# A change to a kernel

A Trainium2 kernel in Tile. Each change is traced through the code before it is run; then its result is given, and at the end why.

## The inputs

From the reference program:

~~~python
D_MODEL = 1024
BATCH = 1
SEQ = 256
DEPTH = 2
HEAD_DIM = 64
MIX_HEADS = 12
MIX_WIDTH = MIX_HEADS * HEAD_DIM
MEM_HEADS = 4
MEM_WIDTH = MEM_HEADS * HEAD_DIM
MEM_LEN = 256
CONV_WIDTH = 3
ROPE_DIM = HEAD_DIM // 4
ROPE_THETA = 500000.0
MOBA_BLOCK = 256
MOBA_TOPK = 3
MOBA_Q_CHUNK = 16
D_FF = 2816
N_EXPERTS = 8
TOP_K = 2
LN_EPS = 1e-5
N_A_LAYERS = DEPTH // 2
N_B_LAYERS = DEPTH - N_A_LAYERS
N_DENSE = (DEPTH + 1) // 2
N_MOE = DEPTH // 2
DEEPNORM_ALPHA = float((2 * DEPTH) ** 0.25)
DEEPNORM_BETA = float((8 * DEPTH) ** -0.25)
ATTN_SCALE = HEAD_DIM ** -0.5
kernel_name = 'hybrid_shortconv_moba_yoco_deepnorm_moe'
_drawn_inputs = setup_inputs
def setup_inputs(seed: int = 0) -> dict:
    key = jax.random.key(seed)
    ks = jax.random.split(key, 20)
    f32 = jnp.float32
    def nrm(k, shape, scale):
        return jax.random.normal(k, shape, f32) * scale
    x = nrm(ks[0], (BATCH, SEQ, D_MODEL), 1.0)
    mem = nrm(ks[1], (BATCH, MEM_LEN, D_MODEL), 1.0)
    offset = jax.random.randint(ks[2], (BATCH, 1), 0, 1024, dtype=jnp.int32)
    positions = offset + jnp.arange(SEQ, dtype=jnp.int32)[None, :]
    w_in_a = nrm(ks[3], (N_A_LAYERS, D_MODEL, 3 * MIX_WIDTH + MEM_WIDTH), D_MODEL ** -0.5)
    conv_a = nrm(ks[4], (N_A_LAYERS, CONV_WIDTH, MIX_WIDTH), CONV_WIDTH ** -0.5)
    w_q_b = nrm(ks[5], (N_B_LAYERS, D_MODEL, MIX_WIDTH + MEM_WIDTH), D_MODEL ** -0.5)
    w_kv_shared = nrm(ks[6], (D_MODEL, 2 * MIX_WIDTH), D_MODEL ** -0.5)
    w_mem_kv = nrm(ks[7], (DEPTH, D_MODEL, 2 * MEM_WIDTH), D_MODEL ** -0.5)
    w_o = nrm(ks[8], (DEPTH, MIX_WIDTH + MEM_WIDTH, D_MODEL), (MIX_WIDTH + MEM_WIDTH) ** -0.5 * DEEPNORM_BETA)
    ln1_g = 1.0 + nrm(ks[9], (DEPTH, D_MODEL), 0.02)
    ln1_b = nrm(ks[10], (DEPTH, D_MODEL), 0.02)
    ln2_g = 1.0 + nrm(ks[11], (DEPTH, D_MODEL), 0.02)
    ln2_b = nrm(ks[12], (DEPTH, D_MODEL), 0.02)
    w_gu_dense = nrm(ks[13], (N_DENSE, D_MODEL, 2 * D_FF), D_MODEL ** -0.5)
    w_down_dense = nrm(ks[14], (N_DENSE, D_FF, D_MODEL), D_FF ** -0.5 * DEEPNORM_BETA)
    w_router = nrm(ks[15], (N_MOE, D_MODEL, N_EXPERTS), D_MODEL ** -0.5)
    w_gu_moe = nrm(ks[16], (N_MOE, N_EXPERTS, D_MODEL, 2 * D_FF), D_MODEL ** -0.5)
    w_down_moe = nrm(ks[17], (N_MOE, N_EXPERTS, D_FF, D_MODEL), D_FF ** -0.5 * DEEPNORM_BETA)
    return {'x': x, 'mem': mem, 'positions': positions, 'w_in_a': w_in_a, 'conv_a': conv_a,
            'w_q_b': w_q_b, 'w_kv_shared': w_kv_shared, 'w_mem_kv': w_mem_kv, 'w_o': w_o,
            'ln1_g': ln1_g, 'ln1_b': ln1_b, 'ln2_g': ln2_g, 'ln2_b': ln2_b,
            'w_gu_dense': w_gu_dense, 'w_down_dense': w_down_dense, 'w_router': w_router,
            'w_gu_moe': w_gu_moe, 'w_down_moe': w_down_moe}
def setup_inputs(seed=0):
    import zlib
    import numpy as np
    out = dict(_drawn_inputs(seed))
    spreads = {}
    factors = {}
    for name, (base, spread) in spreads.items():
        noise = np.random.default_rng([zlib.crc32(name.encode()), seed]).standard_normal(out[name].shape)
        drawn = base * np.exp(spread * noise) if base else spread * noise
        out[name] = jnp.asarray(drawn.astype(out[name].dtype))
    for name, factor in factors.items():
        out[name] = (out[name] * factor).astype(out[name].dtype)
    return out
~~~

## The kernel

This version passes the check below. Parts that the changes do not touch are left out, as marked.

~~~python
from contextlib import ExitStack, contextmanager
import numpy as np
import concourse.bacc as _bacc
import concourse.bass as bass
import concourse.tile as tile
from concourse import mybir
from concourse._compat import with_exitstack
from concourse.bass_utils import run_bass_kernel_spmd
from concourse.masks import make_identity
F32 = mybir.dt.float32
F32R = mybir.dt.float32r
BF16 = mybir.dt.bfloat16
I32 = mybir.dt.int32
AF = mybir.ActivationFunctionType
OP = mybir.AluOpType
AX = mybir.AxisListType
P = 128
D = 1024
KT = 8
S = 256
TB = 2
HD = 64
MIX = 768
MEMW = 256
DFF = 2816
NF = DFF // P
NE = 8
HALF = 64
CAP = 96
PARTS = 3
PC = 2048
ALPHA = float(4 ** 0.25)
EPS = 1e-5
SCALE = 0.125
OFF = 1000.0
INV_FREQ = (1.0, 0.1939227432012558, 0.03760603070259094, 0.007292664609849453, 0.0014142135623842478,
            0.00027424818836152554, 5.3182957344688475e-05, 1.0313385246263351e-05)
@with_exitstack
def trunk_kernel(ctx: ExitStack, tc: tile.TileContext, x, mem, positions, w_in_a, conv_a, w_q_b,
# ... lines 40 to 42 left out
    pool = lambda n, **k: tc.tile_pool(name=n, bufs=1, **k)
    const = ctx.enter_context(pool("const"))
    ring = ctx.enter_context(pool("ring"))
    res = ctx.enter_context(pool("res"))
    small = ctx.enter_context(pool("small"))
    psum = ctx.enter_context(pool("psum", space=bass.MemoryType.PSUM))
    ctx.enter_context(tc.manual_schedule())
    def banks(n=2):
        return [psum.tile([P, 512], F32, name="pa", tag="pa", bufs=4) for _ in range(n)]
    def bank():
        return psum.tile([P, 512], F32, name="pb", tag="pb", bufs=4)
    def mm(o, l, r, start, stop=True):
        nc.tensor.matmul(o, l, r, start=start, stop=stop, skip_group_check=True)
    class Stream:
        def __init__(self):
            self.specs, self.parts, self.raw = [], {}, {}
            self.pools, self.split_pools, self.home = [], [], {}
            self.n_dma = self.n_hi = self.n_lo = self.n_got = self.n_done = 0
            self.held = False
            self.spare, self.lag = 0, 1
            self.n_split = 0
        def add(self, *specs):
            self.specs += specs
        def slots(self, pool, tag, bufs):
            self.pools.append([pool, tag, bufs, 0])
            return self.pools[-1]
        def split_slots(self, pool, tag, bufs):
            self.split_pools.append([pool, tag, bufs, 0, bufs])
            return self.split_pools[-1]
        def retire(self, p):
            p[2] = 0
        def drop(self, p):
            assert p[2] == p[3] == 0
        def load(self, limit=None):
            while self.n_dma < min(len(self.specs), limit or len(self.specs)):
                free = [p for p in self.pools if p[3] < p[2]]
                if not free:
                    return
                p = free[0]
                p[3] += 1
                src, dims = self.specs[self.n_dma]
                n = int(np.prod(dims))
                raw = p[0].tile([P, PC], F32, name="raw", tag=p[1], bufs=p[2])
                if len(dims) == 3 and dims[0] == 1:
                    nc.sync.dma_start(raw[:, :n].rearrange("p (b c) -> p b c", b=dims[1]), src[:, 0])
                elif len(dims) == 3:
                    v = raw[:, :n].rearrange("p (a b c) -> p a b c", a=dims[0], b=dims[1])
                    for s in range(dims[1]):
                        nc.sync.dma_start(v[:, :, s], src[:, :, s])
                else:
                    nc.sync.dma_start(raw[:, :n].rearrange("p (a b) -> p a b", a=dims[0]), src)
                self.raw[self.n_dma] = (raw, n, p)
                self.n_dma += 1
        def more(self):
            return self.n_hi < min(self.n_dma, self.n_split) and any(p[3] < p[2] for p in self.split_pools)
        def high(self):
            raw, n, _ = self.raw[self.n_hi]
            p = [p for p in self.split_pools if p[3] < p[2]][0]
            p[3] += 1
            self.home[self.n_hi] = p
            hi = p[0].tile([P, PC], F32R, name="hi", tag="hi" + p[1], bufs=p[2])
            nc.scalar.copy(hi[:, :n], raw[:, :n])
            self.parts[self.n_hi] = [hi[:, :n].rearrange("p (a b) -> p a b", a=self.specs[self.n_hi][1][0])]
            self.n_hi += 1
        def low(self):
            raw, n, p = self.raw.pop(self.n_lo)
            q = self.home[self.n_lo]
            lo = q[0].tile([P, PC], F32R, name="lo", tag="lo" + q[1], bufs=q[4])
            hi = self.parts[self.n_lo][0]
            v = lo[:, :n].rearrange("p (a b) -> p a b", a=hi.shape[1])
            (nc.gpsimd if self.spare > 0 else nc.vector).tensor_sub(
                v, raw[:, :n].rearrange("p (a b) -> p a b", a=hi.shape[1]), hi)
            self.spare -= 1
            self.parts[self.n_lo].append(v)
            self.n_lo += 1
            p[3] -= 1
            self.load()
        def pump(self):
            while not self.held:
                more = self.more()
                if more:
                    self.high()
                if self.n_lo < self.n_hi - (self.lag if self.n_hi < self.n_split else 0):
                    self.low()
                elif not more:
                    return
        def highs(self):
            while self.more():
                self.high()
        def step(self):
            if self.more():
                self.high()
                self.low()
        def lows(self):
            while self.n_lo < self.n_hi:
                self.low()
        def get(self, n=1):
            got = []
            for _ in range(n):
                while self.n_hi <= self.n_got:
                    self.high()
                while self.n_lo <= self.n_got:
                    self.low()
                got.append(self.parts.pop(self.n_got))
                self.n_got += 1
            return got
        def done(self):
            self.home.pop(self.n_done)[3] -= 1
            self.n_done += 1
            self.pump()
        def whole(self):
            assert self.n_got >= self.n_split and self.n_got < self.n_dma
            raw, n, _ = self.raw[self.n_got]
            self.n_got += 1
            return raw[:, :n].rearrange("p (a b) -> p a b", a=self.specs[self.n_got - 1][1][0])
        def passed(self):
            self.raw.pop(self.n_done)[2][3] -= 1
            self.n_done += 1
            self.load()
        @contextmanager
        def hold(self):
            self.held = True
            yield
            self.held = False
            self.pump()
    RAW, RAW2, MORE, SPLIT = 3, 4, 1, 3
    st = Stream()
    st.split_slots(ring, "", SPLIT)
    st.slots(ring, "raw", RAW)
    def rows(w):
        return w.rearrange("(k p) c -> p k c", p=P)
    def split(hi, lo, src):
        nc.scalar.copy(hi, src)
        nc.vector.tensor_sub(lo, src, hi)
    identf = const.tile([P, P], F32, name="identf")
    make_identity(nc, identf)
# ... lines 179 to 182 left out
    xh = act.tile([P, KT, S], F32R, name="xh", tag="xh")
    xl = act.tile([P, KT, S], F32R, name="xl", tag="xl")
    def trans_split(src, hi, lo, tb, halves=(0, 1)):
        for h in halves:
            pt = bank()
            for i in range(4):
                nc.tensor.transpose(pt[:, i * P:(i + 1) * P], src[:, (4 * h + i) * P:(4 * h + i + 1) * P],
                                    identf)
            ptv = pt.rearrange("p (a b) -> p a b", a=4)
            split(hi[:, 4 * h:4 * h + 4, tb * P:(tb + 1) * P], lo[:, 4 * h:4 * h + 4, tb * P:(tb + 1) * P], ptv)
    def last(gen, tasks=(), every=1):
        tasks, v = list(tasks), None
        for i, v in enumerate(gen):
            if i % every == every - 1 and tasks:
                t = tasks.pop(0)
                if t:
                    t()
        for t in tasks:
            if t:
                t()
        return v
# ... lines 204 to 206 left out
        for _ in range(n):
# ... lines 208 to 219 left out
    def prod_ts(dst, piece, ah, al, kt0=0, first=True, done=True, late=False, outer=False):
# ... lines 221 to 225 left out
        dst = list(enumerate(dst))
        for part in [[d] for d in dst] if outer else [dst]:
            start = first
            for i, term in enumerate(terms):
                for k, a, w in term:
                    for j, d in part:
                        mm(d, a(kt0 + k), w[:, k, j * 512:j * 512 + d.shape[-1]], start=start)
                    start = False
                if i + 1 < len(terms):
                    yield
        if done:
            st.done()
        yield
    def rsqrt(v, n):
        z = small.tile([P, n], F32, name="rs_z", tag="rs_z", bufs=2)
        i = small.tile([P, n], I32, name="rs_i", tag="rs_i", bufs=2)
        u = small.tile([P, n], F32, name="rs_u", tag="rs_u", bufs=2)
        nc.vector.tensor_scalar(i, v.bitcast(I32), 1, None, op0=OP.logical_shift_right)
        nc.vector.tensor_scalar(z.bitcast(I32), i, -1.0, float(0x5f3759df), op0=OP.mult, op1=OP.add)
        c = 1.0
        for _ in range(3):
            if n == 1:
                nc.vector.scalar_tensor_tensor(u, z, v, z, op0=OP.mult, op1=OP.mult)
            else:
                nc.vector.tensor_tensor(u, z, v, op=OP.mult)
                nc.vector.tensor_tensor(u, u, z, op=OP.mult)
            nc.vector.scalar_tensor_tensor(z, u, 3.0 / (c * c), z, op0=OP.subtract, op1=OP.mult)
            c = -0.5 * c ** 3
        nc.vector.tensor_scalar(z, z, c, None, op0=OP.mult)
        return z
    def ln_vectors(pool, g, b, tag="ln_gb", **k):
        t = pool.tile([P, 2, D], F32, name="ln_gb", tag=tag, **k)
        for i, v in enumerate((g, b)):
            nc.sync.dma_start(t[:, i], bass.AP(tensor=v.tensor, offset=v.offset, ap=[[0, P], [1, D]]))
        return t
    def ln_sums(dst, old, add):
        stats = small.tile([P, 2, 6], F32, name="ln_st", tag="ln_st", bufs=2)
        for h in range(2):
            sl = slice(h * 512, (h + 1) * 512)
            if add is not None:
                nc.vector.scalar_tensor_tensor(dst[:, sl], old[:, sl], ALPHA, add[h], op0=OP.mult, op1=OP.add)
            nc.vector.bn_stats(stats[:, h], dst[:, sl])
        return stats
    def ln_scale(mv, n):
        v = small.tile([P, n], F32, name="ln_v", tag="ln_v", bufs=2)
        nc.vector.tensor_scalar(v, mv[:, :, 1], EPS, None, op0=OP.add)
        return rsqrt(v, n)
    def ln_apply(dst, sl, mean, z, gb):
        nc.vector.scalar_tensor_tensor(dst[:, sl], dst[:, sl], mean, gb[:, 0, sl], op0=OP.subtract, op1=OP.mult)
        nc.vector.scalar_tensor_tensor(dst[:, sl], dst[:, sl], z, gb[:, 1, sl], op0=OP.mult, op1=OP.add)
    def ln_apply_gpsimd(dst, sl, mean, z, gb):
        nc.gpsimd.tensor_scalar(dst[:, sl], dst[:, sl], mean, z, op0=OP.subtract, op1=OP.mult)
        nc.gpsimd.tensor_mul(dst[:, sl], dst[:, sl], gb[:, 0, sl])
        nc.gpsimd.tensor_add(dst[:, sl], dst[:, sl], gb[:, 1, sl])
    def layer_norm(dst, old, add, gb, mid=None):
        mv = small.tile([P, 1, 2], F32, name="ln_mv", tag="ln_mv", bufs=2)
        stats = ln_sums(dst, old, add)
        if mid:
            mid()
        nc.vector.bn_aggr(mv[:, 0], stats)
        z = ln_scale(mv, 1)
        for h in range(2):
            ln_apply(dst, slice(h * 512, (h + 1) * 512), mv[:, 0, 0:1], z, gb)
    class Unit:
        def __init__(self, pool, q, k, v, causal, oh, ol):
            self.pool, self.q, self.k, self.v, self.causal, self.oh, self.ol = pool, q, k, v, causal, oh, ol
        def scores(self):
            mx = small.tile([P, 2, 2], F32, name="sm_m", tag="sm_m", bufs=2)
            sm = small.tile([P, 2, 2], F32, name="sm_s", tag="sm_s", bufs=2)
            self.p = []
            ps = []
            for qb in range(2):
                nk = P * (qb + 1) if self.causal else S
                s = bank()[:, :2 * nk].rearrange("p (h k) -> p h k", h=2)
                mm(s, self.q[:, qb * P:(qb + 1) * P], self.k[:, :, :nk], start=True)
                if self.causal:
                    mm(s[:, :, nk - P:nk], identb, maskb[:, None, :].to_broadcast([P, 2, P]), start=False)
                nc.vector.tensor_reduce(mx[:, qb], s, axis=AX.X, op=OP.max)
                ps.append((s, nk))
            nc.vector.tensor_scalar(mx, mx, -SCALE, None, op0=OP.mult)
            for qb, (s, nk) in enumerate(ps):
                p = self.pool.tile([P, 2, S], F32, name="prob", tag="prob", bufs=4)
                for h in range(2):
                    nc.scalar.activation(p[:, h, :nk], s[:, h], AF.Exp, bias=mx[:, qb, h:h + 1], scale=SCALE,
                                         accum_out=sm[:, qb, h:h + 1])
# ... lines 311 to 315 left out
        def transp(self):
            self.pt = []
            for h in range(2):
# ... lines 319 to 325 left out
                t = self.pool.tile([P, 2, S], F32, name="probT", tag="probT", bufs=4)
                tf = t.rearrange("p k q -> p (k q)")
                e = nc.scalar.copy if h == 0 else nc.vector.tensor_copy
                if self.causal:
                    e(t[:, 0], ps[:, 0:S])
                    e(t[:, 1, P:], ps[:, S + P:])
                else:
                    e(tf, ps)
                self.pt.append(t)
        def values(self):
            ps = bank()
            for kb in range(2):
                q0 = kb * P if self.causal else 0
                for h in range(2):
                    mm(ps[h * HD:(h + 1) * HD, q0:S], self.v[kb][:, h * HD:(h + 1) * HD],
                       self.pt[h][:, kb, q0:], start=(kb == 0))
            split(self.oh, self.ol, ps[:, :S])
    def cols(w, c0, n, ks=None):
        out, k = [], 0
        for q in ks or [PC // n] * (KT * n // PC):
            out.append((w[:, k:k + q, c0:c0 + n], (q, n)))
            k += q
        return out
    W_O_ORDER = ((0, 2, 6, 4), (6, 0, 2, 4))
    def wo_specs(l):
        return [(rows(w_o[l])[:, k:k + 2], (2, D)) for k in W_O_ORDER[l]]
# ... lines 352 to 354 left out
    NG = NF // 2
    TAIL = 3
# ... lines 357 to 361 left out
    def up_specs(g):
        return [(wg[:, 4 * i:4 * i + 4, :, g * 256:(g + 1) * 256], (4, 2, 256)) for i in range(2)]
    def down_spec(g):
        return (wd[:, 2 * g:2 * g + 2], (2, D))
# ... lines 366 to 373 left out
    CH = [[(0, 2), (2, 8), (10, 8), (18, 4)]] + [[(0, 8), (8, 8), (16, 6)]] * (NE - 1)
    wgu = [w_gu_moe[0, e].rearrange("(k p) (s f) -> p k s f", p=P, s=2) for e in range(NE)]
    wdn = [rows(w_down_moe[0, e]) for e in range(NE)]
    STEPS = [(e, c) for e in range(NE) for c in range(len(CH[e]))]
    def expert_up(e, c):
        f0, nf = CH[e][c]
        w, step = nf * P, PC // (2 * nf * P)
        return [(wgu[e][:, k:k + step, :, f0 * P:f0 * P + w], (step, 2, w)) for k in range(0, KT, step)]
    def expert_down(e, c):
        f0, nf = CH[e][c]
        return [(wdn[e][:, f0 + j:f0 + j + 2], (2, D)) for j in range(0, nf, 2)]
    def expert_specs():
        for i, s in enumerate(STEPS):
            st.add(*expert_up(*s))
            if i > 0:
                st.add(*expert_down(*STEPS[i - 1]))
        st.add(*expert_down(*STEPS[-1]))
    st.n_split = len(st.specs)
    expert_specs()
    more = ExitStack()
    raw1 = st.slots(more.enter_context(pool("more")), "raw1", 2)
    xt = res.tile([P, TB, D], F32, name="xt", tag="xt", bufs=2)
    for h in range(2):
        for tb in range(TB):
            nc.sync.dma_start(xt[:, tb, h * 512:(h + 1) * 512], x[0, tb * P:(tb + 1) * P, h * 512:(h + 1) * 512])
            if tb == 0:
                st.load(h + 1)
    st.load(4)
    mem_t = res.tile([P, TB, D], F32, name="xt", tag="xt", bufs=2)
    for h in range(2):
        for tb in range(TB):
            trans_split(xt[:, tb], xh, xl, tb, (h,))
            if tb == 0:
                st.high()
                st.lows()
    st.load()
    st.pump()
    mh = act.tile([P, KT, S], F32R, name="mh")
    ml = act.tile([P, KT, S], F32R, name="ml")
    qm = act.tile([P, 2, S], F32, name="qm")
    km = act.tile([P, 2, 2, S], F32, name="km")
    vm = act.tile([P, 2, MEMW], F32, name="vm")
    conv = st_mem.enter_context(pool("conv", side="right"))
    cT = conv.tile([P, 6, S], F32, name="cT")
    zT = conv.tile([P, 6, S + 2], F32, name="zT")
    yT = cT
    cw = conv.tile([P, 18], F32, name="cw")
    memT_h = conv.tile([P, KT, S], F32R, name="memT_h")
    memT_l = conv.tile([P, KT, S], F32R, name="memT_l")
    cw_in = conv.tile([18, P], F32, name="cw_in")
    nc.gpsimd.dma_start(cw_in, conv_a[0].rearrange("k (b p) -> (k b) p", p=P))
    nc.gpsimd.memset(zT[:, :, 0:2], 0.0)
    nc.gpsimd.memset(km[0:HD, :, 1, :], 0.0)
    nc.gpsimd.memset(km[HD:P, :, 0, :], 0.0)
    gb = ln_vectors(act, ln1_g[0], ln1_b[0])
    wr = const.tile([P, KT, NE], F32, name="wr")
    nc.gpsimd.dma_start(wr, rows(w_router[0]))
    iota = const.tile([P, PARTS, CAP], F32, name="iota")
    nc.gpsimd.iota(iota, pattern=[[CAP, PARTS], [1, CAP]], base=-int(OFF), channel_multiplier=0,
                   allow_small_or_imprecise_dtypes=True)
    ones = const.tile([P, P], F32, name="ones")
    nc.gpsimd.memset(ones, 1.0)
    before = const.tile([P, P], F32, name="before")
    nc.gpsimd.affine_select(before, ones, pattern=[[1, P]], compare_op=OP.is_gt, fill=0.0, base=0,
                            channel_multiplier=-1)
    lower = const.tile([P, TB, NE, NE], F32, name="lower")
    nc.gpsimd.memset(lower, 1.0)
    nc.gpsimd.affine_select(lower, lower, pattern=[[0, TB], [1, NE], [-1, NE]], compare_op=OP.is_gt, fill=0.0,
                            base=0, channel_multiplier=0)
    posi = const.tile([P, TB], I32, name="posi")
    nc.gpsimd.dma_start(posi, positions[0].rearrange("(t p) -> p t", p=P))
    def load_mem():
        for tb in range(TB):
            nc.sync.dma_start(mem_t[:, tb], mem[0, tb * P:(tb + 1) * P])
    v = last(prod_ws(5, 4, xh, xl), [None, None, load_mem])
    for h in range(2):
        nc.scalar.copy(cT[:, 2 * h:2 * h + 2], v[h])
    ptc = bank()
    nc.tensor.transpose(ptc[:, :18], cw_in, identf[:18, :18])
    nc.vector.tensor_copy(cw, ptc[:, :18])
    st.retire(raw1)
    v = last(prod_ws(2, 4, xh, xl))
    nc.scalar.copy(cT[:, 4:6], v[0])
    nc.vector.tensor_tensor(zT[:, 0:2, 2:], cT[:, 0:2], v[1], op=OP.mult)
    def conv_taps(i):
        nc.vector.tensor_scalar(yT[:, i], zT[:, i, 2:], cw[:, 12 + i:13 + i], None, op0=OP.mult)
        for k in (1, 0):
            nc.vector.scalar_tensor_tensor(yT[:, i], zT[:, i, k:k + S], cw[:, 6 * k + i:6 * k + i + 1],
                                           yT[:, i], op0=OP.mult, op1=OP.add)
# ... lines 463 to 468 left out
    v = last(prod_ws(1, 2, xh, xl), [lambda: conv_taps(0), None, lambda: conv_taps(1), None, lambda: conv_taps(2)])
    nc.scalar.copy(qm, v[0])
    def mem_keys(tasks=()):
        v = last(prod_ws(1, 2, memT_h, memT_l), tasks)
        nc.scalar.copy(km[0:HD, :, 0, :], v[0][0:HD])
        nc.scalar.copy(km[HD:P, :, 1, :], v[0][HD:P])
    def mem_values(tasks=(), tasks2=()):
        pv = bank()
        pc = st.get()[0]
        for mb in range(2):
            sl = slice(mb * P, (mb + 1) * P)
            last(prod_ts([pv[:, mb * MEMW:(mb + 1) * MEMW]], pc, lambda k: memT_h[:, k, sl],
                         lambda k: memT_l[:, k, sl], done=mb == 1), tasks2 if mb else tasks)
        nc.scalar.copy(vm.rearrange("p a b -> p (a b)"), pv)
    def mem_units(pool):
        return [Unit(pool, qm[:, i], km[:, i], [vm[:, kb, i * P:(i + 1) * P] for kb in range(2)], False,
                     mh[:, 6 + i], ml[:, 6 + i]) for i in range(2)]
# ... lines 486 to 492 left out
    def gate_out(v, i0):
        for h in range(len(v)):
            sl = slice(i0 + 2 * h, i0 + 2 * h + 2)
            nc.vector.tensor_tensor(yT[:, sl], yT[:, sl], v[h], op=OP.mult)
            split(mh[:, sl], ml[:, sl], yT[:, sl])
    v = last(prod_ws(2, 4, xh, xl), [None, None, None, units[0].transp, None, units[1].transp, units[0].values,
                                     units[1].values])
# ... lines 500 to 503 left out
    def wo_prod(l, dst, pc, i, tb, done, **kw):
        k0 = W_O_ORDER[l][i]
        sl = slice(tb * P, (tb + 1) * P)
        last(prod_ts(dst, pc, lambda k: mh[:, k0 + k, sl], lambda k: ml[:, k0 + k, sl], first=(i == 0), done=done,
                     **kw))
    x1 = res.tile([P, TB, D], F32, name="xt", tag="xt", bufs=2)
    more = ExitStack()
    raw1 = st.slots(more.enter_context(pool("more")), "raw1", 2)
    st.load()
    dst = [banks(), banks()]
    pcs = []
    for i in range(2):
        pcs += st.get()
        for tb in range(TB):
# ... lines 518 to 520 left out
        wo_prod(0, dst[0], pcs[i], i, 0, False, outer=(i == 3))
    st.lows()
    st.spare = 2
    layer_norm(x1[:, 0], xt[:, 0], dst[0], gb)
    for i in (2, 3):
        wo_prod(0, dst[1], pcs[i], i, 1, True, outer=(i == 3))
# ... lines 527 to 530 left out
        gb = ln_vectors(act, ln2_g[0], ln2_b[0])
# ... lines 532 to 537 left out
    def up(g):
        v = last(prod_ws(2, 4, xh, xl))
        sg = ffn.tile([P, 2, S], F32, name="sg", tag="sg", bufs=2)
        hh = ffn.tile([P, 2, S], F32R, name="hh", tag="hh", bufs=TAIL + 1)
        hl = ffn.tile([P, 2, S], F32R, name="hl", tag="hl", bufs=TAIL + 1)
        nc.scalar.activation(sg, v[0], AF.Silu)
        nc.vector.tensor_tensor(sg, sg, v[1], op=OP.mult)
        split(hh, hl, sg)
        hT[g] = (hh, hl)
    def down(g, pc, tb, done, **kw):
        hh, hl = hT[g]
        sl = slice(tb * P, (tb + 1) * P)
        last(prod_ts(dn[tb], pc, lambda k: hh[:, k, sl], lambda k: hl[:, k, sl], first=(g == 0), done=done,
                     **kw))
    posf = const.tile([P, TB], F32, name="posf")
    cs = const.tile([P, TB, 2, 8], F32, name="cs")
    sn = const.tile([P, TB, 2, 8], F32, name="sn")
    ang = const.tile([P, TB, 8], F32, name="ang")
    red = const.tile([P, TB, 8], F32, name="red")
# ... lines 557 to 589 left out
    x2 = res.tile([P, TB, D], F32, name="xt", tag="xt", bufs=2)
# ... lines 591 to 593 left out
    st.spare = 2
# ... lines 595 to 603 left out
    gb = ln_vectors(act, ln1_g[1], ln1_b[1])
    att = st_att.enter_context(pool("att1"))
    kb = att.tile([P, 6, 2, S], F32, name="kb")
    vb = att.tile([P, 2, MIX], F32, name="vb")
    qT = att.tile([P, 6, S], F32, name="qT")
    nc.gpsimd.memset(kb[0:HD, :, 1, :], 0.0)
    nc.gpsimd.memset(kb[HD:P, :, 0, :], 0.0)
    identb = att.tile([P, P], BF16, name="identb")
    make_identity(nc, identb)
    maskb = att.tile([P, P], BF16, name="maskb")
# ... lines 614 to 616 left out
    def token_prod(pt, pcs, tb, done=True, late=False):
        sl = slice(tb * P, (tb + 1) * P)
        for i, pc in enumerate(pcs):
            yield from prod_ts([pt[1][:, :MIX - 512] if i == 2 else pt[0]], pc, lambda k: xh[:, k, sl],
                               lambda k: xl[:, k, sl], kt0=4 * (i % 2), first=(i != 1), done=done and tb == 1,
                               late=(late and i == 0))
    def rope(pt, tb):
        t = att.tile([P, 12, HD], F32, name="roped", tag="roped", bufs=2)
        a = att.tile([P, 12, 2, 8], F32, name="rot")
# ... lines 626 to 636 left out
    def turn_heads(t, tb, i0, n, keys):
        ps = bank()
        for i in range(n):
            nc.tensor.transpose(ps[:, i * P:(i + 1) * P], t[:, (i0 + i) * P:(i0 + i + 1) * P], identf)
        v = ps[:, :n * P].rearrange("p (i t) -> p i t", i=n)
        sl = slice(tb * P, (tb + 1) * P)
        if keys:
            nc.vector.tensor_copy(kb[0:HD, i0:i0 + n, 0, sl], v[0:HD])
            nc.scalar.copy(kb[HD:P, i0:i0 + n, 1, sl], v[HD:P])
        else:
            nc.scalar.copy(qT[:, i0:i0 + n, sl], v)
    def turn_task(store, tb, i0, n, keys):
        return lambda: turn_heads(store[tb], tb, i0, n, keys)
    kt, qt = {}, {}
    pcs = st.get(3)
    for tb in range(TB):
        pt = banks()
        last(token_prod(pt, pcs, tb, late=(tb == 0)), [] if tb else [None] * 9 + [lambda: trans_split(x2[:, 1], xh, xl, 1)])
        kt[tb] = rope(pt, tb)
    v = last(prod_ws(1, 2, xh, xl), [None, turn_task(kt, 0, 0, 4, True), None, turn_task(kt, 0, 4, 2, True)])
    nc.scalar.copy(qm, v[0])
    units = mem_units(att)
    units += [Unit(att, qT[:, i], kb[:, i], [vb[:, k, i * P:(i + 1) * P] for k in range(2)], True,
# ... lines 660 to 671 left out
    def value_rows(tb, tasks):
        pt = banks()
        last(token_prod(pt, pcs, tb), tasks)
        nc.scalar.copy(vb[:, tb, :512], pt[0])
        nc.vector.tensor_copy(vb[:, tb, 512:], pt[1][:, :MIX - 512])
    u = units[2:]
    st.spare = 8
# ... lines 679 to 682 left out
    dst = [banks(), banks()]
# ... lines 684 to 704 left out
    st_att.close()
    early = ctx.enter_context(pool("early", side="right"))
    st.slots(early, "raw2", RAW2)
    st.load()
    x3 = res.tile([P, TB, D], F32, name="xt", tag="xt", bufs=2)
    wo_prod(1, dst[0], pcs[3], 3, 0, False, outer=True)
    st.spare = 8
    layer_norm(x3[:, 0], x2[:, 0], dst[0], gb)
    wo_prod(1, dst[1], pcs[2], 2, 1, True)
    wo_prod(1, dst[1], pcs[3], 3, 1, True, outer=True)
    st.lows()
    lg = small.tile([P, TB, NE], F32, name="lg")
    xf = {}
    def turn_rows(tb):
        xf[tb] = early.tile([P, KT, P], F32, name="xf", tag="y", bufs=3)
        for h in range(2):
            pt = bank()
            for i in range(4):
                nc.tensor.transpose(pt[:, i * P:(i + 1) * P], x3[:, tb, (4 * h + i) * P:(4 * h + i + 1) * P],
                                    identf)
            (nc.vector.tensor_copy if h else nc.scalar.copy)(
                xf[tb][:, 4 * h:4 * h + 4].rearrange("p a b -> p (a b)"), pt)
    def logits(tb):
        ps = bank()
        for k in range(KT):
            mm(ps[:, :NE], xf[tb][:, k], wr[:, k], start=(k == 0), stop=(k == KT - 1))
        (nc.vector.tensor_copy if tb else nc.scalar.copy)(lg[:, tb], ps[:, :NE])
    layer_norm(x3[:, 1], x2[:, 1], dst[1], gb, lambda: turn_rows(0))
    st.drop(split4)
    st1.close()
    moe = ctx.enter_context(pool("moe"))
    xth = moe.tile([P, TB, D], F32R, name="xth")
    xtl = res.tile([P, TB, D], F32R, name="xtl", tag="xt", bufs=2)
    raw3 = st.slots(moe, "raw3", 1)
    st.slots(moe, "raw5", MORE)
    st.slots(ring, "hi", SPLIT)
    st.slots(ring, "lo", SPLIT)
    st.load()
    T3 = [P, TB, NE]
    T4 = [P, TB, NE, NE]
    rt = lambda n, s=T3: moe.tile(s, F32, name=n)
    mx = rt("r_mx", [P, TB])
    pe, sel, rank, gates, slot = rt("r_p"), rt("r_sel"), rt("r_rank"), rt("r_gates"), rt("r_slot")
    g4, e4 = [moe.tile(T4, F32, name=n, tag="sT", bufs=5) for n in ("r_g4", "r_e4")]
    cnt = rt("r_cnt", [P, NE + 1])
    cnti = moe.tile([P, NE + 1], I32, name="r_cnti")
    counts = []
    def row_parts(tb):
        nc.scalar.copy(xth[:, tb], x3[:, tb])
        (nc.vector if tb else nc.gpsimd).tensor_sub(xtl[:, tb], x3[:, tb], xth[:, tb])
    def select():
        other, own = lg[:, :, None, :].to_broadcast(T4), lg[:, :, :, None].to_broadcast(T4)
        nc.vector.tensor_tensor(g4, other, own, op=OP.is_gt)
        nc.vector.tensor_tensor(e4, other, own, op=OP.is_equal)
        nc.vector.tensor_tensor(e4, e4, lower, op=OP.mult)
        nc.vector.tensor_tensor(g4, g4, e4, op=OP.add)
        nc.vector.tensor_reduce(rank, g4, axis=AX.X, op=OP.add)
        nc.vector.tensor_scalar(sel, rank, 2.0, None, op0=OP.is_lt)
    def number():
        ps = bank()
        mm(ps[:, 0:NE], before, sel[:, 0], start=True)
        mm(ps[:, NE:2 * NE], ones, sel[:, 0], start=False)
        mm(ps[:, NE:2 * NE], before, sel[:, 1], start=False)
        nc.vector.scalar_tensor_tensor(slot, sel, -OFF, ps[:, :2 * NE].rearrange("p (t e) -> p t e", t=TB),
                                       op0=OP.mult, op1=OP.add)
    pcs = [st.whole() for _ in range(2)]
    hd = {}
    def first_columns(pt, tb, k0, k1):
        for k in range(k0, k1):
            mm(pt, xf[tb][:, k], pcs[k // 4][:, k % 4], start=(k == 0))
    def first_hidden(tb, pt):
        h = moe.tile([P, 512], F32, name="h", tag="h", bufs=2)
        nc.scalar.activation(h[:, :256], pt[:, :256], AF.Silu)
        nc.vector.tensor_tensor(h[:, :256], h[:, :256], pt[:, 256:], op=OP.mult)
        hd[tb] = moe.tile([P, 2, 256], F32R, name="hd", tag="hd", bufs=2)
        split(hd[tb][:, 0], hd[tb][:, 1], h[:, :256])
    def router_gates():
        nc.vector.tensor_reduce(mx, lg, axis=AX.X, op=OP.max)
        nc.vector.tensor_tensor(pe, lg, mx[:, :, None].to_broadcast(T3), op=OP.subtract)
        nc.scalar.activation(pe, pe, AF.Exp)
        nc.vector.tensor_tensor(pe, pe, sel, op=OP.mult)
        nc.vector.tensor_reduce(mx, pe, axis=AX.X, op=OP.add)
        nc.vector.reciprocal(mx, mx)
        nc.vector.tensor_tensor(gates, pe, mx[:, :, None].to_broadcast(T3), op=OP.mult)
    def count():
        ps = bank()
        for tb in range(TB):
            mm(ps[:, :NE], ones, sel[:, tb], start=(tb == 0))
        nc.vector.tensor_copy(cnt[:, :NE], ps[:, :NE])
        nc.vector.tensor_reduce(cnt[:, NE:], ps[:, :NE], axis=AX.X, op=OP.max)
        nc.vector.tensor_copy(cnti, cnt)
    def load_counts():
        for e in range(NE + 1):
            counts.append(nc.values_load(cnti[0:1, e:e + 1], min_val=0, max_val=S))
    acc = x3
    BATCHES = ((0, 1), (2, 3, 4), (5, 6, 7))
    def experts(part):
        xg, oneh, turned, hs, hxs, hts, htxs, ys = {}, {}, {}, {}, {}, {}, {}, {}
        tasks = []
        def one_hots(es):
            so = moe.tile([P, TB, len(es), CAP], F32R, name="so", tag="so", bufs=2)
            g = moe.tile([P, KT, len(es), CAP], F32, name="xg", tag="xg", bufs=2)
            for tb in range(TB):
                for i, e in enumerate(es):
                    nc.vector.tensor_scalar(so[:, tb, i], iota[:, part], slot[:, tb, e:e + 1], None,
                                            op0=OP.is_equal)
            for i, e in enumerate(es):
                oneh[e] = so[:, :, i]
                xg[e] = g[:, :, i]
            return so, g
        def gather(so, g, k):
            ps = bank()
            n = so.shape[2] * CAP
            for j, src in enumerate((xth, xtl)):
                for tb in range(TB):
                    mm(ps[:, :n], src[:, tb, k * P:(k + 1) * P], so[:, tb].rearrange("p e s -> p (e s)"),
                       start=(j == 0 and tb == 0))
            (nc.vector.tensor_copy if k % 2 else nc.scalar.copy)(g[:, k].rearrange("p e s -> p (e s)"), ps[:, :n])
        def turn_hot(e):
            ps = bank()
            for tb in range(TB):
                nc.tensor.transpose(ps[:CAP, tb * P:(tb + 1) * P], oneh[e][:, tb].bitcast(F32), identf)
            turned[e] = moe.tile([P, TB, P], F32R, name="sT", tag="sT", bufs=5)
            nc.scalar.copy(turned[e][:CAP].rearrange("p t s -> p (t s)"), ps[:CAP, :TB * P])
        def batch_tasks(es):
            made = []
            return ([lambda: made.extend(one_hots(es))] + [lambda k=k: gather(*made, k) for k in range(KT)] +
                    [lambda e=e: turn_hot(e) for e in es])
        def some(n):
            for _ in range(min(n, len(tasks))):
                tasks.pop(0)()
        def up(e, c):
            w = CH[e][c][1] * 64
            g, (pg, pu) = xg[e], banks(2)
            pcs, k = [], 0
            while k < KT:
                pcs.append(st.whole())
                for i in range(pcs[-1].shape[1]):
                    for q in range(4):
                        o = q % 2 * 64
                        mm((pu if q > 1 else pg)[o:o + 64, :w], g[:, k, :HALF], pcs[-1][:, i, q * w:(q + 1) * w],
                           start=(k == 0))
                    k += 1
            h = moe.tile([P, 512], F32, name="h", tag="h", bufs=2)
# ... lines 849 to 852 left out
        def up_more(e, c, pcs):
            w = CH[e][c][1] * 64
            g, (px,) = xg[e], banks(1)
            k = 0
            for piece in pcs:
                for i in range(piece.shape[1]):
                    for q in range(4):
                        mm(px[32 * q:32 * q + 32, :w], g[:, k, HALF:], piece[:, i, q * w:(q + 1) * w],
                           start=(k == 0))
                    k += 1
            h = hxs[e, c]
            nc.scalar.activation(h[64:, :w], px[:64, :w], AF.Silu)
            nc.vector.tensor_tensor(h[64:, :w], h[64:, :w], px[64:, :w], op=OP.mult)
        def turn(e, c):
            n = CH[e][c][1] // 2
            h = hs.pop((e, c))
            t = hts[e, c] = moe.tile([P, 8, HALF], F32, name="hT", tag="hT", bufs=2)
            ps = bank()
            for j in range(n):
                nc.tensor.transpose(ps[:, j * P:(j + 1) * P], h[:, j * P:(j + 1) * P], identf)
            nc.scalar.copy(t[:, :2 * n].rearrange("p (b j) t -> p j b t", b=2),
                           ps[:, :n * P].rearrange("p (j b t) -> p j b t", j=n, b=2))
        def turn_more(e, c):
            n = CH[e][c][1] // 2
            h, t = hxs.pop((e, c)), htxs[e, c]
            ps = bank()
            for j in range(n):
                nc.tensor.transpose(ps[:, j * 64:(j + 1) * 64], h[64:, j * P:(j + 1) * P], identf[64:, 64:])
            nc.vector.tensor_copy(t[:, :2 * n].rearrange("p (b j) t -> p j b t", b=2),
                                  ps[:, :n * 64].rearrange("p (j b t) -> p j b t", j=n, b=2))
        def down_more(e, c, pcs):
            t, j = htxs.pop((e, c)), 0
            for piece in pcs:
                for i in range(piece.shape[1]):
                    for q in range(4):
                        mm(down.yx[32 * q:32 * q + 32, :256], t[:, j], piece[:, i, 256 * q:256 * q + 256],
                           start=(c == j == 0))
                    j += 1
            if c == len(CH[e]) - 1:
                for q in range(4):
                    nc.vector.tensor_copy(down.ya[HALF:CAP, 256 * q:256 * q + 256],
                                          down.yx[32 * q:32 * q + 32, :256])
        def down(e, c, pcs):
            t = hts.pop((e, c))
            j = 0
            for piece in pcs:
                for i in range(piece.shape[1]):
                    for q in range(2):
                        mm(down.y[64 * q:64 * q + 64], t[:, j], piece[:, i, 512 * q:512 * q + 512],
                           start=(c == j == 0))
                    j += 1
                st.passed()
        def rows_split(e):
            ya = down.ya
            yh, yl = [early.tile([P, D], F32R, name=n, tag="y", bufs=3) for n in ("yh", "yl")]
            for q in range(2):
                nc.scalar.copy(ya[:HALF, 512 * q:512 * q + 512], down.y[64 * q:64 * q + 64])
            split(yh[:CAP], yl[:CAP], ya[:CAP])
            ys[e] = yh, yl
        def scatter(e, tb, h):
            sl = slice(h * 512, (h + 1) * 512)
            ps = bank()
            for i in range(2):
                mm(ps, turned[e][:CAP, tb], ys[e][i][:CAP, sl], start=(i == 0))
            nc.vector.scalar_tensor_tensor(acc[:, tb, sl], ps, gates[:, tb, e:e + 1], acc[:, tb, sl],
                                           op0=OP.mult, op1=OP.add)
        def scatter_tasks(e):
            return [lambda tb=tb, h=h: scatter(e, tb, h) for h in range(2) for tb in range(TB)]
        def first_gather():
            ps = bank()
            for i in range(2):
                for tb in range(TB):
                    for j in range(2):
                        mm(ps[:, i * CAP:(i + 1) * CAP], hd[tb][:, j, i * P:(i + 1) * P], oneh[0][:, tb],
                           start=(i == tb == j == 0))
            hts[0, 0] = moe.tile([P, 8, HALF], F32, name="hT", tag="hT", bufs=2)
            htxs[0, 0] = moe.tile([P, 8, CAP - HALF], F32, name="hTx", tag="hTx", bufs=2)
            v = ps[:, :2 * CAP].rearrange("p (a b) -> p a b", a=2)
            nc.scalar.copy(hts[0, 0][:, :2], v[:, :, :HALF])
            nc.vector.tensor_copy(htxs[0, 0][:, :2], v[:, :, HALF:])
        def first_step(gathers):
            pt = banks(2)
            first_columns(pt[0], 0, 0, KT)
            logits(0)
            turn_rows(1)
            first_hidden(0, pt[0])
            logits(1)
            select()
            row_parts(1)
            row_parts(0)
            first_columns(pt[1], 1, 0, 6)
            number()
            count()
            first_columns(pt[1], 1, 6, KT)
            for _ in range(2):
                st.passed()
            for t in gathers[:1 + KT]:
                t()
            first_hidden(1, pt[1])
            load_counts()
        def first_acc():
            router_gates()
            for tb in range(TB):
                nc.vector.tensor_scalar(acc[:, tb], x3[:, tb], ALPHA, None, op0=OP.mult)
        def more_than_half(e):
            return tc.If(counts[e] > HALF + CAP * part)
        def turn_both(prev, same, also=None):
            if prev in hs:
                turn(*prev)
                htxs[prev] = moe.tile([P, 8, CAP - HALF], F32, name="hTx", tag="hTx", bufs=2)
            turns = same and prev in hxs
            if also:
                with more_than_half(e):
                    if turns:
                        turn_more(*prev)
                    also()
        def down_both(prev, same):
            pe_, pc_ = prev
            pcs = [st.whole() for _ in range(0, CH[pe_][pc_][1], 2)]
            if pc_ == 0:
                down.y, down.yx = bank(), bank()
                down.ya = early.tile([P, D], F32, name="ya", tag="y", bufs=3)
                nc.gpsimd.memset(down.ya[HALF:CAP], 0.0)
            with more_than_half(pe_):
                if prev in hxs:
                    turn_more(*prev)
                down_more(pe_, pc_, pcs)
            some(2)
            down(pe_, pc_, pcs)
        t = batch_tasks(BATCHES[0])
        prev = STEPS[0]
        if part == 0:
            first_step(t)
            tasks += [first_gather] + t[1 + KT:] + [first_acc]
        else:
            for f in t:
                f()
        for i, (e, c) in enumerate(STEPS):
            if (e, c) == (NE - 1, 2):
                st.retire(raw3)
            for b in BATCHES[1:]:
                if e == b[0] - 1 and c == 0:
                    tasks += batch_tasks(b)
            if part == 0 and i == 0:
                continue
            pcs = up(e, c)
            some(3)
            hxs[e, c] = moe.tile([P, 512], F32, name="hx", tag="hx", bufs=2)
            if i > 0:
                turn_both(prev, prev[0] == e, lambda: up_more(e, c, pcs))
            else:
                with more_than_half(e):
                    up_more(e, c, pcs)
            for _ in pcs:
                st.passed()
            if i > 0:
                down_both(prev, prev[0] == e)
                if prev[1] == len(CH[prev[0]]) - 1:
                    rows_split(prev[0])
                    tasks += scatter_tasks(prev[0])
            prev = e, c
        turn_both(prev, False)
        down_both(prev, False)
        rows_split(STEPS[-1][0])
        for t in tasks + scatter_tasks(STEPS[-1][0]):
            t()
    experts(0)
    st.drop(raw3)
    gb = ln_vectors(moe, ln2_g[1], ln2_b[1], tag="raw3")
    for part in range(1, PARTS):
        with tc.If(counts[NE] > CAP * part):
            expert_specs()
            st.load()
            experts(part)
    mv = small.tile([P, TB, 2], F32, name="ln_mv2")
    for tb in range(TB):
        nc.vector.bn_aggr(mv[:, tb], ln_sums(acc[:, tb], None, None))
    z = ln_scale(mv, TB)
    for tb in range(TB):
        for f, sl in ((ln_apply_gpsimd, slice(896, D)), (ln_apply, slice(0, 448)), (ln_apply, slice(448, 896))):
            f(acc[:, tb], sl, mv[:, tb, 0:1], z[:, tb:tb + 1], gb)
            nc.sync.dma_start(out[0, tb * P:(tb + 1) * P, sl], acc[:, tb, sl])
def kernel(**inputs):
    nc = _bacc.Bacc("TRN2", target_bir_lowering=False, num_devices=1)
    arrays, aps = {}, {}
    for name, a in inputs.items():
        a = np.ascontiguousarray(np.asarray(a))
        arrays[f"in_{name}_dram"] = a
        aps[name] = nc.dram_tensor(f"in_{name}_dram", a.shape, mybir.dt.from_np(a.dtype),
                                   kind="ExternalInput").ap()
    shape = tuple(np.shape(inputs["x"]))
    out = nc.dram_tensor("out_0_dram", shape, F32, kind="ExternalOutput").ap()
    with tile.TileContext(nc) as tc:
        trunk_kernel(tc, out=out, **aps)
    r = run_bass_kernel_spmd(nc, [arrays], core_ids=[0])
    return r.results[0]["out_0_dram"]
~~~

## The check

Each version is built for the chip and then run in the instruction-level simulator with its race detector on. The run must end, and the outputs must be finite and agree with the reference within bounds. A version can fail by a data race, a semaphore race, a deadlock, NaN or inf, wrong values, a read of memory that it has not written, or a refusal by the build. The simulator fills memory that was never written with NaN and refuses most reads of bytes that still belong to an earlier tile. Tile gives a tile its slot at its first write; tiles of one tag take their slots in the order in which the code first writes them, while other ready work may be reordered; a deadlock over slots is found when the kernel is built. The race detector takes semaphore waits and drains, with what follows from them, as order. Queue order serves between TensorE's matmuls and transposes, except in the row-tile case below; on another engine it does not order a compute instruction's write after an earlier compute instruction's read, whatever the distance. It also counts as data races, when nothing orders them, two engines on one PSUM bank and 32-partition quadrant, reads included; two matmuls from different row tiles of one tiling mode into one bank and quadrant; and two Pool instructions in which different Q7 cores both read or both write the same 16 partitions, the cores being counted from each operand's start partition. A wait on an engine's compute instruction covers its earlier compute instructions. Most reads of SBUF or PSUM bytes last written under another tensor's name are refused, padding included.

## Change 1, to the kernel above

~~~diff
--- before.py
+++ after.py
@@ -270,11 +270,13 @@
         v = small.tile([P, n], F32, name="ln_v", tag="ln_v", bufs=2)
         nc.vector.tensor_scalar(v, mv[:, :, 1], EPS, None, op0=OP.add)
         return rsqrt(v, n)
-    def ln_apply(dst, sl, mean, z, gb):
-        nc.vector.scalar_tensor_tensor(dst[:, sl], dst[:, sl], mean, gb[:, 0, sl], op0=OP.subtract, op1=OP.mult)
+    def ln_apply(dst, sl, mean, z, gb, src=None):
+        src = dst if src is None else src
+        nc.vector.scalar_tensor_tensor(dst[:, sl], src[:, sl], mean, gb[:, 0, sl], op0=OP.subtract, op1=OP.mult)
         nc.vector.scalar_tensor_tensor(dst[:, sl], dst[:, sl], z, gb[:, 1, sl], op0=OP.mult, op1=OP.add)
-    def ln_apply_gpsimd(dst, sl, mean, z, gb):
-        nc.gpsimd.tensor_scalar(dst[:, sl], dst[:, sl], mean, z, op0=OP.subtract, op1=OP.mult)
+    def ln_apply_gpsimd(dst, sl, mean, z, gb, src=None):
+        src = dst if src is None else src
+        nc.gpsimd.tensor_scalar(dst[:, sl], src[:, sl], mean, z, op0=OP.subtract, op1=OP.mult)
         nc.gpsimd.tensor_mul(dst[:, sl], dst[:, sl], gb[:, 0, sl])
         nc.gpsimd.tensor_add(dst[:, sl], dst[:, sl], gb[:, 1, sl])
     def layer_norm(dst, old, add, gb, mid=None):
@@ -889,9 +891,10 @@
                            start=(c == j == 0))
                     j += 1
             if c == len(CH[e]) - 1:
+                yh, yl, ya = ys[e]
                 for q in range(4):
-                    nc.vector.tensor_copy(down.ya[HALF:CAP, 256 * q:256 * q + 256],
-                                          down.yx[32 * q:32 * q + 32, :256])
+                    nc.vector.tensor_copy(ya[HALF:CAP, 256 * q:256 * q + 256], down.yx[32 * q:32 * q + 32, :256])
+                split(yh[HALF:CAP], yl[HALF:CAP], ya[HALF:CAP])
         def down(e, c, pcs):
             t = hts.pop((e, c))
             j = 0
@@ -903,12 +906,10 @@
                     j += 1
                 st.passed()
         def rows_split(e):
-            ya = down.ya
-            yh, yl = [early.tile([P, D], F32R, name=n, tag="y", bufs=3) for n in ("yh", "yl")]
+            yh, yl, _ = ys[e]
             for q in range(2):
-                nc.scalar.copy(ya[:HALF, 512 * q:512 * q + 512], down.y[64 * q:64 * q + 64])
-            split(yh[:CAP], yl[:CAP], ya[:CAP])
-            ys[e] = yh, yl
+                sl = slice(512 * q, 512 * q + 512)
+                split(yh[:HALF, sl], yl[:HALF, sl], down.y[64 * q:64 * q + 64])
         def scatter(e, tb, h):
             sl = slice(h * 512, (h + 1) * 512)
             ps = bank()
@@ -971,8 +972,10 @@
             pcs = [st.whole() for _ in range(0, CH[pe_][pc_][1], 2)]
             if pc_ == 0:
                 down.y, down.yx = bank(), bank()
-                down.ya = early.tile([P, D], F32, name="ya", tag="y", bufs=3)
-                nc.gpsimd.memset(down.ya[HALF:CAP], 0.0)
+                ys[pe_] = [early.tile([P, D], t, name=n, tag="y", bufs=3)
+                           for n, t in (("yh", F32R), ("yl", F32R), ("ya", F32))]
+                for t in ys[pe_][:2]:
+                    nc.gpsimd.memset(t[HALF:CAP].bitcast(F32), 0.0)
             with more_than_half(pe_):
                 if prev in hxs:
                     turn_more(*prev)
@@ -1016,22 +1019,29 @@
         rows_split(STEPS[-1][0])
         for t in tasks + scatter_tasks(STEPS[-1][0]):
             t()
+    def finish():
+        y = moe.tile([P, TB, D], F32, name="y_out", tag="raw5", bufs=MORE)
+        mv = small.tile([P, TB, 2], F32, name="ln_mv2", tag="ln_mv2", bufs=1)
+        for tb in range(TB):
+            nc.vector.bn_aggr(mv[:, tb], ln_sums(acc[:, tb], None, None))
+        z = ln_scale(mv, TB)
+        for tb in range(TB):
+            for f, sl in ((ln_apply_gpsimd, slice(896, D)), (ln_apply, slice(0, 448)), (ln_apply, slice(448, 896))):
+                f(y[:, tb], sl, mv[:, tb, 0:1], z[:, tb:tb + 1], gb, acc[:, tb])
+                nc.sync.dma_start(out[0, tb * P:(tb + 1) * P, sl], y[:, tb, sl])
     experts(0)
     st.drop(raw3)
     gb = ln_vectors(moe, ln2_g[1], ln2_b[1], tag="raw3")
-    for part in range(1, PARTS):
-        with tc.If(counts[NE] > CAP * part):
+    finish()
+    with tc.If(counts[NE] > CAP):
+        expert_specs()
+        st.load()
+        experts(1)
+        with tc.If(counts[NE] > 2 * CAP):
             expert_specs()
             st.load()
-            experts(part)
-    mv = small.tile([P, TB, 2], F32, name="ln_mv2")
-    for tb in range(TB):
-        nc.vector.bn_aggr(mv[:, tb], ln_sums(acc[:, tb], None, None))
-    z = ln_scale(mv, TB)
-    for tb in range(TB):
-        for f, sl in ((ln_apply_gpsimd, slice(896, D)), (ln_apply, slice(0, 448)), (ln_apply, slice(448, 896))):
-            f(acc[:, tb], sl, mv[:, tb, 0:1], z[:, tb:tb + 1], gb)
-            nc.sync.dma_start(out[0, tb * P:(tb + 1) * P, sl], acc[:, tb, sl])
+            experts(2)
+        finish()
 def kernel(**inputs):
     nc = _bacc.Bacc("TRN2", target_bir_lowering=False, num_devices=1)
     arrays, aps = {}, {}
~~~

### Trace

1. Diff, hunk by hunk.
 - `ln_apply` and `ln_apply_gpsimd` gain `src`, so the first operation may read another tile.
 - `down_more`, last chunk: copies `down.yx` into `ya[HALF:CAP]`, then splits into `yh`/`yl[HALF:CAP]`, all inside the `If`.
 - `rows_split`: splits `down.y` from PSUM straight into rows 0..63 of `yh`/`yl`.
 - `down_both`, `pc_ == 0`: creates `yh`, `yl`, `ya` (tag `"y"`, `bufs=3`) and has Pool zero rows 64..95 of `yh` and `yl`. Before, only `ya` was made and zeroed there.
 - Tail: `finish()` writes `y_out` (tag `"raw5"`, one slot) and DMAs it out. It runs once unconditionally and again inside `If(counts[NE] > CAP)`, where part 2 is nested.

2. `src` in the layer norm. Only `finish` passes `acc[:, tb]`; other callers keep `dst`. Both engines write every column of `y`: 896..1023, 0..447 and 448..895. Later operations read only `dst`, already written under the name `y_out`. `acc` is only read, so a later part can keep accumulating into it. Closed.

3. Legality of `split(yh[:HALF, sl], yl[:HALF, sl], down.y[64 * q:64 * q + 64])`. ScalarE reads 64 PSUM partitions by 512 columns and writes SBUF rows 0..63. VectorE then takes one PSUM and one SBUF input. For q=1 their start partitions are 64 and 0. The Trainium skill's hazard concerns two SBUF inputs in different quadrants, and its PSUM limit is one PSUM tensor input per VectorE instruction; neither is violated. Do ScalarE and VectorE collide on `down.y`'s bank? The subtraction reads `hi`, which the copy in the same call writes. For q=1 the copy is on partitions 64..127 while the q=0 subtraction is on 0..63, and Tile also serialises same-bank pairs of two engines within one tile. Closed.

4. Rows 64..95 of `yh`/`yl`: who writes them when the branch is not taken? `nc.gpsimd.memset(t[HALF:CAP].bitcast(F32), 0.0)` does, under the same tile names; zero has the same bits either way. When taken, the four copies fill all 1024 columns of `ya[HALF:CAP]` from quadrants of `down.yx` before the split reads them. `scatter` reads `[:CAP]`, that is rows 0..63 plus 64..95. No unwritten read results. Whether the builder objects to an F32 memset feeding an F32R operand is not shown.

5. `finish` and `raw5`. The tile is 2·1024·4 = 8192 bytes per partition, equal to `raw`'s `PC`·4. Is the slot free? All part-0 pieces have been taken and passed by the end of `experts(0)`, and the last `passed()` has nothing left to load. In the conditional part, `st.load()` reuses `raw5` after the first `finish`'s output DMAs have released it. The second `finish` takes the slot after that part's pieces. Since release needs the DMAs' completion, the second writes to `out` follow the first ones through this slot chain. Closed.

6. Nesting: part 2 is required only if `counts[NE] > 192`, which implies more than 96, so nesting keeps the semantics. With part 1 absent, the first `finish` leaves the final result. `ln_vectors` into `raw3` follows retirement and `drop(raw3)`. Closed.

7. Slots of tag `"y"`: is a slot available when `yh` and `yl` of the next expert are first written? Part 0 run by hand:
 - After `first_step`, the queue holds `first_gather`, two `turn_hot` and `first_acc`. Step (0,1) runs three, then `down_both((0,0))` takes slots for `yh0`, `yl0`; `xf` is finished, so three were free. `ya0` takes the third inside the last chunk's `If`.
 - Step (1,0): `batch_tasks((2,3,4))` adds 1+8+3 = 12. `some(3)` and `some(2)` leave 7. `rows_split(0)` follows, and 4 scatters are appended: 11.
 - Step (1,1): `some(3)` leaves 8, namely 4 batch tasks and all 4 scatters of expert 0. Then `down_both((1,0))` writes the `yh1` and `yl1` memsets.
 `ya0` has been released, giving one slot. `yh0` and `yl0` are still to be read by every `scatter(0, ...)`, none of which has been issued. The second memset has no slot.

8. Does the next `some` close it? `some(2)` follows the memsets and the `with more_than_half(pe_)` block, and takes two batch tasks. After step (1,1) the queue holds 6; step (1,2) leaves 1; step (2,0) runs the last scatter. The release therefore comes many instructions and several `If` blocks after the memset.
 A middle trip, (3,1): the queue is the 4 scatters of expert 2, and `some(3)` runs three, with the fourth still reading both tiles. So the count fails even there. The earlier code needed one slot at this point (`ya`) and two only at `rows_split`, by when the scatters were issued.

9. Can the scheduler postpone the memset? Tile may move other ready work ahead of a blocked first write. Between memset and scatter stands an `If`, which is scheduled as a discrete unit. Could the scatters go before that unit? Each takes a `bank()` of tag `pb`, whose first write must follow that of `down.yx`, written inside this `If` by `down_more`. So the scatters stay behind the `If`. The remaining escape is the memset itself sliding past the `If`. For expert 1 the data would allow it: `yh1` is first needed by the `If` of (2,0), after the last scatter. Yet the body is under `tc.manual_schedule()`, and the memset is written in the block before a branch. If that block must be complete before the branch, the memset waits for a release behind the branch, a cycle found at build.

10. Remaining place: last expert. `down_both(prev, False)` and `rows_split` use `ys[7]` made at (7,0)'s `down_both`; no new slot is needed.

11. Forecast. The strongest finding is step 7: two slots needed while three-slot tag `"y"` can give one, with the release written beyond an `If`. It fails as a slot deadlock at build unless the blocked Pool memset may cross the conditional blocks, which is the uncertainty left. All other hunks close.

Verdict before the run: it deadlocks (chance of passing: 36 in 100).

### Result

The version deadlocked.

~~~text
DeadlockException: Deadlock detected!
Tile yl_5187 (needed by I-5190, InstMemset from kernel.py::978) is waiting for a slot of tag 'y' of pool 'early' (bufs=3); all of that tag's slots are held by yh_4546, yh_5186, yl_4547.
If the tiles on a line above must be live at the same time, raise bufs= for their tag or give some of them another tag.
  line 1055, in kernel: with tile.TileContext(nc) as tc:
~~~

## Trying a fix

Step 7 found this: `yl_5187` is expert 1's `yl`, blocked in its memset; `yh_4546` and `yl_4547` are expert 0's, awaiting scatters, and `yh_5186` fills the third slot. The repair must allocate after those scatters; larger `bufs=3` would need space not shown to exist.

~~~diff
--- before.py
+++ after.py
@@ -973,4 +973,5 @@
             if pc_ == 0:
                 down.y, down.yx = bank(), bank()
+            if pc_ == len(CH[pe_]) - 1:
                 ys[pe_] = [early.tile([P, D], t, name=n, tag="y", bufs=3)
                            for n, t in (("yh", F32R), ("yl", F32R), ("ya", F32))]
~~~

Only the last chunk uses these tiles. For expert 1 the queue goes 11, 6, 1, and `some(3)` of (2,0) empties it before the new memsets; the second long queue, before (5,0), counts alike. Three tiles then fit three slots exactly. The banks keep their order. The remaining risk is a fault the build had not reached, chiefly the F32 memset feeding an F32R matmul, or the nested `If` with the second `finish`. Chance of passing: 80 in 100.

The patched version passed the check.

The check passed, so the slots suffice, and the build accepts the F32 memset and the nested `If` with the second `finish` after it, inside the outer `If`; no hunk was tested alone, and the patched version was not run on a chip. "Only the last chunk uses these tiles" is too narrow: `rows_split` and `scatter` use them afterwards. The patch cures the fault, giving up early zeroing. More `bufs` is another place, its space unshown.

## Why change 1 failed

The deciding rule: a tile takes its slot at its first write, and the slot is freed only after the tile's last use, read or write, here the scatters' reads. Here the releases, written behind the blocked memset and the `If` after it, never came. Before the change only `ya` was taken at `pc_ == 0`; `yh` and `yl` came in `rows_split`, after the previous expert's scatters.

On a chip. The build stops while the instructions are being ordered, so no program exists and nothing reaches a chip.

The trace in hindsight. Step 7 decided it, and its count of one free slot for two memsets holds. Step 8's counts hold too: 6 after (1,1), 1 after (1,2), and one scatter left at (3,1).

Step 9 left open whether the memset could slide past the `If`, resting on a guess about `tc.manual_schedule()`. The result settles that it did not escape; the message does not say which edge held it. Step 4's doubt about an F32 memset feeding F32R operands is settled for the build by the patched version, which keeps that line.

Step 10 was wrong that no new slot is needed: `ya` of expert 7 is created with `yh` and `yl`, but its first write, and so its slot, comes inside the last chunk's `If`, as step 7 says of `ya0`. The slots of expert 6's tiles are free by then, since its scatters were issued during (7,1).

To carry over. When a change moves a tile's first write earlier, such as a memset hoisted to a loop's first chunk, count the tag's slots at the new point. Check in the task queue whether the previous tiles' last readers have already been issued, above all when an `If` stands between.
